# A change to a kernel

A Trainium2 kernel in Tile. Each change is traced through the code before it is run; then its result is given, and at the end why.

## The inputs

From the reference program:

~~~python
D_MODEL = 1024
BATCH = 1
SEQ = 512
DEPTH = 1
CHUNK = 64
CONV_WIDTH = 31
CONV_DIM = D_MODEL
RWKV_DIM = D_MODEL
RWKV_HEAD = 64
RWKV_HEADS = RWKV_DIM // RWKV_HEAD
DECAY_LORA = 64
AAA_LORA = 64
GATE_LORA = 128
D_FF = 4 * D_MODEL
N_BRANCH = 2
RMS_EPS = 1e-6
LN_EPS = 1e-5
GN_EPS = 64e-5
RWKV_COLS = 3 * RWKV_DIM + DECAY_LORA + AAA_LORA + GATE_LORA
IN_COLS = 2 * CONV_DIM + RWKV_COLS + N_BRANCH * D_MODEL
kernel_name = 'hybrid_conformer_rwkv7_adaln_block'
_first_inputs = setup_inputs
_narrow_inputs = setup_inputs
~~~

The reference program's inputs, by name, type and shape:

~~~text
x: float32 [1, 512, 1024]
c: float32 [1, 1024]
w_ada: float32 [1, 1024, 6144]
b_ada: float32 [1, 6144]
g_norm1: float32 [1, 1024]
w_in: float32 [1, 1024, 7424]
conv_w: float32 [1, 31, 1024]
conv_b: float32 [1, 1024]
conv_ln_g: float32 [1, 1024]
conv_ln_b: float32 [1, 1024]
w_conv_pw: float32 [1, 1024, 1024]
b_conv_pw: float32 [1, 1024]
rwkv_mix: float32 [1, 3328]
rwkv_w0: float32 [1, 1024]
rwkv_w2: float32 [1, 64, 1024]
rwkv_a0: float32 [1, 1024]
rwkv_a2: float32 [1, 64, 1024]
rwkv_g2: float32 [1, 128, 1024]
rwkv_k_k: float32 [1, 1024]
rwkv_k_a: float32 [1, 1024]
rwkv_r_k: float32 [1, 16, 64]
rwkv_gn_g: float32 [1, 1024]
rwkv_gn_b: float32 [1, 1024]
w_rwkv_o: float32 [1, 1024, 1024]
w_out: float32 [1, 1024, 1024]
g_norm2: float32 [1, 1024]
w_ff1: float32 [1, 1024, 4096]
w_ff2: float32 [1, 4096, 1024]
g_final: float32 [1024]
~~~

## The kernel

This version passes the check below. Parts that the changes do not touch are left out, as marked.

~~~python
from contextlib import ExitStack, contextmanager
import concourse.bass as bass
import concourse.tile as tile
from concourse import mybir
from concourse._compat import with_exitstack
F32 = mybir.dt.float32
F32R = mybir.dt.float32r
AF = mybir.ActivationFunctionType
ALU = mybir.AluOpType
AX = mybir.AxisListType
PSUM = bass.MemoryType.PSUM
P = 128
T = 512
D = 1024
KC = 8
C = 64
NCH = 8
TAPS = 31
WINDOWS = ("cccckk|rrgg", "vvcccckk|rrgg", "vvcccckk|rrgg", "vvggggg|ggggg")
STAGE, BELOW, STEPS = 4, 10, 2
OFF = 5
EARLY = 2
PAD = TAPS - 1
KAPPA = 0.6065306597126334
VEC = {}
_n = 0
for _name, _w in (
    ("c", 8), ("b_ada", 48), ("g_norm1", 8), ("conv_b", 8), ("ln_g", 8), ("ln_b", 8), ("b_pw", 8),
    ("mix", 26), ("w0", 8), ("a0", 8), ("k_k", 8), ("k_a", 8), ("r_k", 8), ("gn_g", 8), ("gn_b", 8),
    ("g_norm2", 8), ("g_final", 8), ("conv_w", 8 * TAPS),
):
    VEC[_name] = (_n, _w)
    _n += _w
NVEC = _n
CST = {}
# ... lines 36 to 39 left out
NCST = _n
@with_exitstack
def tile_block(ctx: ExitStack, tc: tile.TileContext, xT, vec, cst, x0, w_ada, w_in, w2a2, g2w,
               w_pw, w_o, w_out, w_ff1, w_ff2, out):
    nc = tc.nc
    sb = ctx.enter_context(tc.tile_pool(name="sb", bufs=1))
    pools = {}
    ps = ctx.enter_context(tc.tile_pool(name="ps", bufs=1, space=PSUM))
    dve, act, pool, pe = nc.vector, nc.scalar, nc.gpsimd, nc.tensor
    cnt = [0]
    def nm(s):
        cnt[0] += 1
        return f"{s}{cnt[0]}"
    @contextmanager
    def forward(section, g=0, shift=True):
        off = FORWARD[section][g]
        if not off:
            yield
            return
        with tc.high_priority(offset=off):
            a = tc.cur_priority
            yield
            n = tc.cur_priority - a
        if shift:
            tc.cur_priority += n
    A2 = {"BK", "Pt", "s4", "X", "tm", "TT", "kk", "w2t"}
    def t2k(shape=(P, T), dt=F32, tag="t2k", bufs=9):
        home = sb if tag == "t2k" else pools["A2" if tag in A2 else "A"]
        return home.tile(list(shape), dt, name=nm(tag), tag=tag, bufs=bufs)
    def b8(dt=F32, shape=(P, 4, T)):
        return sb.tile(list(shape), dt, name=nm("b8"), tag="b8", bufs=4)
    def g8(dt=F32, shape=(P, 4, T)):
        return pools["B"].tile(list(shape), dt, name=nm("g8"), tag="g8", bufs=8)
    def psum(tag, bufs, shape=(P, T), name=None):
        return ps.tile(list(shape), F32, name=nm(name or tag), tag=tag, bufs=bufs)
    def pmisc(shape=(P, T), name="misc"):
        return psum("misc", 2, shape, name)
    vt = sb.tile([P, NVEC], F32, name="vt")
    ct = sb.tile([P, NCST - P], F32, name="ct")
    def V(name, j=0, w=1):
        o = VEC[name][0] + j
        return vt[:, o:o + w]
    def K(name):
        o, w = CST[name]
        return ct[:, o:o + w]
    ident, gmask, blk32 = (K(n) for n in ("ident", "gmask", "blk32"))
    ones = sb.tile([P, P], F32, name="ones")
    pool.memset(ones, 1.0)
    cmask = sb.tile([P, T], F32, name="cmask")
# ... lines 89 to 91 left out
    cols = sb.tile([P, 136], F32, name="cols")
# ... lines 93 to 99 left out
    for i, e in enumerate((1e-6, 1e-5, 64e-5)):
        pool.memset(eps[:, i:i + 1], e)
    def weighted_sum(dst, terms, split=None):
        so_far, n = psum("acc", 1), len(terms)
        def add(i0, i1):
            for i in range(i0, i1):
                row, col = terms[i]
                if i == 0:
                    dve.tensor_scalar(so_far, row, col, None, ALU.mult)
                else:
                    dve.scalar_tensor_tensor(dst if i == n - 1 else so_far, row, col, so_far, ALU.mult, ALU.add)
        add(0, split or n)
        return lambda: add(split, n)
    def weighted_steps(dst, terms, base):
        so_far, n = psum("acc", 1), len(terms)
        for i, (row, col) in enumerate(terms):
            dve.scalar_tensor_tensor(dst if i == n - 1 else so_far, row, col, so_far if i else base, ALU.mult, ALU.add)
            yield 1
    def ada_sum(m, half, pieces, alloc):
        c0 = m * D + half * 512
        acc = sb.tile([P, 512], F32, name=nm("asum"), tag="asum", bufs=2)
        kc, rows = 0, []
        for n in pieces:
            wa = alloc(n)
            nc.sync.dma_start(wa, w_ada[kc * P:(kc + n) * P, c0:c0 + 512].rearrange("(k p) c -> p k c", p=P))
            rows += [(wa[:, i, :], csil[:, kc + i:kc + i + 1]) for i in range(n)]
            kc += n
        weighted_sum(acc, rows)
        return acc
    def ada_col(m, sums):
        pc = pmisc((P, 8))
        for half in range(2):
            for j in range(4):
                o = pc[:, half * 4 + j:half * 4 + j + 1]
                pe.matmul(o, sums[half][:, j * P:(j + 1) * P], ones[:, 0:1], start=True, stop=True)
        dve.tensor_tensor(ada[:, m * 8:m * 8 + 8], pc, V("b_ada", m * 8, 8), ALU.add)
    def rms_sum(src, ssum, kc):
        if kc == 0:
            act.activation(ssum, src, AF.Square)
        else:
            sq = sb.tile([P, T], F32, name=nm("nsq"), tag="nsq", bufs=2)
            act.activation(sq, src, AF.Square)
            dve.tensor_tensor(ssum, ssum, sq, ALU.add)
    def bcast_rows(dst, rows):
        for q in range(4):
            pe.matmul(dst[:, q * P:(q + 1) * P], e4[:, q, :], rows, start=True, stop=True)
    def rms_rows(pq, sq, start, stop):
        for q in range(4):
            pe.matmul(pq[32 * q:32 * q + 32, :], ones[:, 0:32], sq[:, q * P:(q + 1) * P], start=start, stop=stop,
                      tile_position=(0, 32 * q))
    def rms_finish(ssum, ei):
        pq = pmisc((P, P))
        rms_rows(pq, ssum, True, True)
        return rms_tail(pq, ei)
    def rms_tail(pq, ei):
        rt = sb.tile([P, P], F32, name=nm("nrm"), tag="nrm", bufs=1)
        act.activation(rt, pq, AF.Sqrt, scale=1.0 / D, bias=eps[:, ei:ei + 1])
        dve.reciprocal(rt, rt)
        pr = pmisc((P, T), "rmsb")
        bcast_rows(pr, rt)
        return pr
    def pair(al=None):
        t = [(al or b8)(F32R) for _ in range(2)]
        return lambda kc: t[kc // 4][:, kc % 4, :]
    last, last_low, dense_log = [None], [None], []
    def wload(src, r0, c0, own=None):
        raw = sb.tile([P, KC, P], F32, name=nm("raw"), tag="raw", bufs=2)
        nc.sync.dma_start(raw, src[r0:r0 + D, c0:c0 + P].rearrange("(k p) c -> p k c", p=P))
        wH, wL = ((own or sb).tile([P, KC, P], F32R, name=nm(n), tag="e" + n if own else n, bufs=2) for n in ("wH", "wL"))
        act.copy(wH, raw)
        last_low[0] = pool.tensor_tensor(wL, raw, wH, ALU.subtract)
        return wH, wL, raw
    def wmul(w, aH, aL):
        wH, wL, raw = w
        acc, steps = psum("mm", 3), []
        for kc in range(KC):
            steps.append(pe.matmul(acc, wH[:, kc, :], aH(kc), start=kc == 0, stop=False))
            steps.append(pe.matmul(acc, wH[:, kc, :], aL(kc), start=False, stop=False))
            steps.append(pe.matmul(acc, wL[:, kc, :], aH(kc), start=False, stop=kc == KC - 1))
        last[0] = steps[-1]
        dense_log.append(steps)
        return acc
    def dense(src, r0, c0, aH, aL):
        return wmul(wload(src, r0, c0), aH, aL)
    def after_dense():
        return tc.issue_after(last[0].ins)
    @contextmanager
    def amid(n, d=-1):
        with forward("amid", shift=False), tc.issue_after(dense_log[d][n].ins):
            yield
    def shift_mul(raw, col, eng):
        with tc.issue_after(last_low[0].ins):
            eng.tensor_tensor(raw, raw, col.unsqueeze(2).to_broadcast([P, KC, P]), ALU.mult)
        return raw
    def chunk_sum(raw):
        red = t2k((P, P))
        dve.reduce_sum(red, raw.rearrange("p k c -> p c k"), AX.X)
        return red
    def shift_col(dst, raw, col, eng):
        red = chunk_sum(shift_mul(raw, col, eng))
        with after_dense():
            pe.matmul(dst, red, ones[:, 0:1], start=True, stop=True)
    def w_in_block(c0):
        return dense(w_in, 0, c0, hH, hL)
    def shifted(acc, dst, j):
        act.activation(dst, acc, AF.Copy, scale=mix1[:, j:j + 1])
        dve.scalar_tensor_tensor(dst[:, 1:T], acc[:, 0:T - 1], V("mix", j), dst[:, 1:T], ALU.mult, ALU.add)
    stM = ExitStack()
    mid = stM.enter_context(tc.tile_pool(name="mid", bufs=1))
    st0 = ExitStack()
    start = st0.enter_context(tc.tile_pool(name="start", bufs=1))
    order = ExitStack()
    order.enter_context(tc.manual_schedule())
    xt = [start.tile([P, 4, T], F32, name=nm("xb"), tag="xb", bufs=2) for i in range(2)]
# ... lines 214 to 220 left out
    def wa_load(m, half, pieces, homes=()):
        c0, kc, r = m * D + half * 512, 0, []
        for n in pieces:
            wa = homes[kc // 4][:, kc % 4:kc % 4 + n] if homes else start.tile([P, n, 512], F32, name=nm("wa"), tag="wa", bufs=5)
            nc.sync.dma_start(wa, w_ada[kc * P:(kc + n) * P, c0:c0 + 512].rearrange("(k p) c -> p k c", p=P))
            r += [wa[:, i, :] for i in range(n)]
            kc += n
        return r
    def wa_sum(acc, rows, kcs):
        for kc in kcs:
            dve.scalar_tensor_tensor(acc, rows[kc], csil[:, kc:kc + 1], acc, ALU.mult, ALU.add)
    def wa_acc():
        return sb.tile([P, 512], F32, name=nm("asum"), tag="asum", bufs=2)
    def wa_cols(pc, w, col):
        for j in range(4):
            pe.matmul(pc[:, j:j + 1], w[:, j * P:(j + 1) * P], col, start=True, stop=True)
    def warm(n):
        t = psum("ch", 1)
        for i in range(n):
            pe.matmul(t[:, 0:P], ones, cmask[:, 0:P], start=True, stop=True)
    gal = lambda dt: start.tile([P, 4, T], dt, name=nm("g8"), tag="g8", bufs=4)
    gH, gL = pair(gal), pair(gal)
    early = [D, 0, D + P, P]
    ew = [tuple((sb if n < 2 and i < 2 else start).tile([P, KC, P], dt, name=nm("ew"), tag=tag if n < 2 and i < 2 else "e" + tag,
# ... lines 245 to 248 left out
    def early_load(half):
        for (wH, wL, raw), c0 in zip(ew, early):
            nc.sync.dma_start(raw[:, half * 4:half * 4 + 4], w_in[half * 512:half * 512 + 512, c0:c0 + P].rearrange("(k p) c -> p k c", p=P))
    def early_high(i, half):
        k = slice(half * 4, half * 4 + 4)
        act.copy(ew[i][0][:, k], ew[i][2][:, k])
    def early_low(i, half, eng):
        wH, wL, raw = ew[i]
        k = slice(half * 4, half * 4 + 4)
        eng.tensor_tensor(wL[:, k], raw[:, k], wH[:, k], ALU.subtract)
    def early_mul(i, kcs):
        (wH, wL, raw), acc = ew[i], eacc_p[i]
        for kc in kcs:
            pe.matmul(acc, wH[:, kc, :], gH(kc), start=kc == 0, stop=False)
            pe.matmul(acc, wL[:, kc, :], gH(kc), start=False, stop=False)
            last[0] = pe.matmul(acc, wH[:, kc, :], gL(kc), start=False, stop=kc == KC - 1)
    def early_rows(kc):
        for i in range(4):
            early_mul(i, (kc,))
    def scale(half, pcs):
        b, o = slice(8 + half * 4, 12 + half * 4), slice(half * 4, half * 4 + 4)
        for i, pc in enumerate(pcs):
            dve.tensor_tensor(ada[:, b], pc, ada[:, b] if i else V("b_ada", 8 + half * 4, 4), ALU.add)
        dve.scalar_tensor_tensor(G1[:, o], ada[:, b], 1.0, V("g_norm1", half * 4, 4), ALU.add, ALU.mult)
    def scaled_high(kc):
        act.activation(gH(kc), x0f(kc), AF.Copy, scale=G1[:, kc:kc + 1])
    def scaled_low(kc):
        dve.scalar_tensor_tensor(gL(kc), x0f(kc), G1[:, kc:kc + 1], gH(kc), ALU.mult, ALU.subtract)
    def normed(kc):
        pool.tensor_tensor(x0f(kc), x0f(kc), rs, ALU.mult)
    pq = pmisc((P, P))
    for kc in range(KC):
        sq = sb.tile([P, T], F32, name=nm("nsq"), tag="nsq", bufs=2)
# ... lines 282 to 343 left out
    blk = start.tile([P, P], F32, name="blk")
# ... lines 345 to 347 left out
    for i in range(4):
# ... lines 349 to 352 left out
        if i % 2:
            zp[i // 2] = mid.tile([P, PAD + T], F32, name=nm("z"), tag="z", bufs=3)
# ... lines 355 to 368 left out
    def h_row(kc):
        t = t2k()
        if kc % 2:
            act.activation(t, x0f(kc), AF.Identity, scale=G1[:, kc:kc + 1], bias=ada[:, kc:kc + 1])
        else:
            dve.tensor_scalar(t, x0f(kc), G1[:, kc:kc + 1], ada[:, kc:kc + 1], ALU.mult, ALU.add)
        rows.append(t)
    def low_rank_mul(i, kc):
        acc, (wH, wL, raw) = lacc[i], lw[i]
        pe.matmul(acc, wH[:, kc, :], hH(kc), start=kc == 0, stop=False)
        pe.matmul(acc, wL[:, kc, :], hH(kc), start=False, stop=False)
        last[0] = pe.matmul(acc, wH[:, kc, :], hL(kc), start=False, stop=kc == KC - 1)
# ... lines 381 to 395 left out
    blkr = mid.tile([P, P], F32R, name="blkr")
    act.copy(blkr, blk)
    xwa = t2k()
    sgx = mid.tile([P, T], F32, name="sgx")
    shifted(lacc[0], xwa, 24)
    act.activation(xwa[0:64, :], xwa[0:64, :], AF.Tanh)
    XW, XA = (mid.tile([P, T], F32R, name=n) for n in ("XW", "XA"))
# ... lines 403 to 413 left out
    csum = mid.tile([P, T], F32, name="csum")
    dram = ctx.enter_context(tc.tile_pool(name="dram", bufs=1, space=bass.MemoryType.DRAM))
    conv_d = [dram.tile([P, T], F32, name=f"conv{j}", tag=f"conv{j}") for j in range(KC)]
    queue, ready, zs = [], {}, [None] * KC
    anchor = [None]
    def pin(i):
        return tc.keep_in_program_order(i)
    def block(c0, done):
        wH, wL, raw = wload(w_in, 0, c0)
        acc = psum("mm", 3)
        for kc in range(KC):
            for n, (a_, b_) in enumerate(((wH, hH), (wH, hL), (wL, hH))):
                end = kc == KC - 1 and n == 2
                pin(pe.matmul(acc, a_[:, kc, :], b_(kc), start=kc == n == 0, stop=end))
                if end:
                    done(acc)
                yield
    def fill(n):
        while n and queue:
            name, gen = queue[0]
            if next(gen, gen) is gen:
                ready[name] = True
                queue.pop(0)
            else:
                n -= 1
    def need(name):
        while name not in ready:
            fill(1)
    def conv_in(p):
        sz = []
        def gate(acc):
            sz.append(t2k(tag="cv", bufs=2))
            act.activation(sz[0], acc, AF.Sigmoid)
        def times(acc):
            z = mid.tile([P, PAD + T], F32, name=nm("z"), tag="z", bufs=3)
            pool.memset(z[:, 0:PAD], 0.0)
            dve.tensor_tensor(z[:, PAD:], acc, sz[0], ALU.mult)
            set_z(p, z)
        return [((p, "b"), block(D + p * P, gate)), ((p, "z"), block(p * P, times))]
    def set_z(p, z):
        def taps():
            base = t2k(tag="co", bufs=2)
            w = lambda j: V("conv_w", p * TAPS + j)
            act.activation(base, z[:, 0:T], AF.Identity, scale=w(0), bias=V("conv_b", p))
            for j in range(1, OFF):
                t = sb.tile([P, T], F32, name=nm("nsq"), tag="nsq", bufs=2)
                act.activation(t, z[:, j:j + T], AF.Copy, scale=w(j))
                pool.tensor_tensor(base, base, t, ALU.add)
            yield 0
            o = csum if p == 0 else t2k(tag="co", bufs=2)
            yield from weighted_steps(o, [(z[:, j:j + T], w(j)) for j in range(OFF, TAPS)], base)
            nc.sync.dma_start(conv_d[p], o)
            if p:
                pool.tensor_tensor(csum, csum, o, ALU.add)
        taps_left.append(taps())
        next(taps_left[-1])
    taps_left = []
    def tap(n=1):
        for _ in range(n):
            while taps_left:
                if anchor[0] is None:
                    got = next(taps_left[0], 0)
                else:
                    with tc.issue_after(anchor[0]):
                        got = next(taps_left[0], 0)
                if got != 0:
                    break
                taps_left.pop(0)
    NB = 2
    yo_d = [dram.tile([P, T], F32, name=f"yo{j}", tag=f"yo{j}") for j in range(KC)]
    vb_d = [dram.tile([P, T], F32, name=f"vb{j}", tag=f"vb{j}") for j in range(KC)]
    def r3(ap):
        return ap.rearrange("p (c t) -> p c t", t=C)
    def atile(tag, shape, bufs=1):
        return pools["A2" if tag in A2 else "A"].tile(list(shape), F32, name=nm(tag), tag=tag, bufs=bufs)
    class Grp:
        pass
    def group(g):
        G = Grp()
        G.g, G.blocks = g, [g * NB + b for b in range(NB)]
        G.k, G.a, G.sg, G.sq, G.r, G.v, G.vb = ([None] * NB for _ in range(7))
        G.Pt, G.Pi, G.BK, G.kkn, G.kp, G.bonus = ([None] * NB for _ in range(6))
        return G
    def k_block(G, b):
        def done(acc):
            p = G.blocks[b]
            G.k[b] = t2k(tag="kk", bufs=2)
            shifted(acc, G.k[b], 8 + p)
            G.sq[b] = t2k()
            act.activation(G.sq[b], G.k[b], AF.Square, scale=V("k_k", p))
        return ("k", G.blocks[b]), block(R0 + D + G.blocks[b] * P, done)
    def r_block(G, b):
        def done(acc):
            G.r[b] = t2k()
            shifted(acc, G.r[b], G.blocks[b])
        return ("r", G.blocks[b]), block(R0 + G.blocks[b] * P, done)
    def v_block(G, b):
        def done(acc):
            G.v[b] = t2k()
            shifted(acc, G.v[b], 16 + G.blocks[b])
        return ("v", G.blocks[b]), block(R0 + 2 * D + G.blocks[b] * P, done)
    def low_rank(G, b):
        p = G.blocks[b]
        w2t = pools["A2"].tile([P, 2, P], F32, name=nm("w2t"), tag="w2t", bufs=1)
        nc.sync.dma_start(w2t, w2a2[:, :, p * P:(p + 1) * P])
        w2H = pools["A2"].tile([P, 2, P], F32R, name=nm("w2H"), tag="w2H", bufs=1)
        w2L = pools["A2"].tile([P, P], F32R, name=nm("w2L"), tag="w2L", bufs=1)
        act.copy(w2H, w2t)
        for i in range(2):
            o = slice(64 * i, 64 * i + 64)
            dve.tensor_tensor(w2L[o], w2t[o, i], w2H[o, i], ALU.subtract)
        pw, pa = pmisc(name="pw"), pmisc(name="pa")
        for i, (dst, X) in enumerate(((pw, XW), (pa, XA))):
            o = slice(64 * i, 64 * i + 64)
            pin(pe.matmul(dst, w2H[:, i], X, start=True, stop=False))
            pin(pe.matmul(dst, w2L[o], X[o], start=False, stop=True))
        G.sg[b], G.a[b] = t2k(), t2k()
        act.activation(G.sg[b], pw, AF.Sigmoid, bias=V("w0", p))
        act.activation(G.a[b], pa, AF.Sigmoid, bias=V("a0", p))
        dve.tensor_tensor_scan(G.sg[b], cmask, G.sg[b], 0.0, ALU.mult, ALU.add)
    def norms(G):
        pss = pmisc((P, NB, P), "ss")
        for b in range(NB):
            for q in range(4):
                pin(pe.matmul(pss[32 * q:32 * q + 32, b, :], blk32, G.sq[b][:, q * P:(q + 1) * P], start=True, stop=True,
                              tile_position=(0, 32 * q)))
        G.rn = t2k((P, NB, P), tag="rn", bufs=1)
        G.sqrt = act.activation(G.rn, pss, AF.Sqrt)
        dve.tensor_scalar(G.rn, G.rn, 1e-12, None, ALU.max)
        dve.reciprocal(G.rn, G.rn)
        G.PC = atile("PC", (P, NB, NCH), 2)
        for b in range(NB):
            Pt = G.Pt[b] = atile("Pt", (P, NCH, C + 1), 2)
            pool.memset(Pt[:, :, 0:1], 1.0)
            G.Pi[b] = t2k()
            with tc.issue_after(G.sqrt.ins):
                act.activation(Pt[:, :, 1:], r3(G.sg[b]), AF.Exp, scale=-KAPPA)
                act.activation(G.Pi[b], G.sg[b], AF.Exp, scale=KAPPA)
            pool.tensor_copy(G.PC[:, b, :], Pt[:, :, C])
    def decay_k(G, b):
        p, k, a = G.blocks[b], G.k[b], G.a[b]
        prn = pmisc(name="prn")
        for q in range(4):
            pin(pe.matmul(prn[:, q * P:(q + 1) * P], e4[:, q, :], G.rn[:, b, :], start=True, stop=True))
        kkn = G.kkn[b] = t2k()
        dve.scalar_tensor_tensor(kkn, k, V("k_k", p), prn, ALU.mult, ALU.mult)
        BK = G.BK[b] = atile("BK", (P, NCH, 3 * C), 2)
        ka = t2k()
        pool.tensor_tensor(ka, kkn, a, ALU.mult)
        dve.tensor_tensor(BK[:, :, C:2 * C], r3(ka), r3(G.Pi[b]), ALU.mult)
        act.activation(a, a, AF.Identity, scale=V("k_a", p), bias=ka1[:, p:p + 1])
        kp = G.kp[b] = t2k()
        pool.tensor_tensor(kp, k, a, ALU.mult)
        dve.tensor_tensor(BK[:, :, 0:C], r3(kp), r3(G.Pi[b]), ALU.mult)
        act.copy(BK[64:128, :, 2 * C:3 * C], BK[64:128, :, 0:C])
    def mul_ar(G, b):
        p, r = G.blocks[b], G.r[b]
        if b == 0:
            G.AR = atile("AR", (P, NB, NCH, 2 * C))
        dve.scalar_tensor_tensor(G.AR[:, b, :, 0:C], r3(G.kkn[b]), -1.0, G.Pt[b][:, :, 0:C], ALU.mult, ALU.mult)
        dve.tensor_tensor(G.AR[:, b, :, C:2 * C], r3(r), G.Pt[b][:, :, 1:], ALU.mult)
        dve.scalar_tensor_tensor(r, r, V("r_k", p), G.kp[b], ALU.mult, ALU.mult)
        rH, rL = t2k(dt=F32R), t2k(dt=F32R)
        act.copy(rH, r)
        pool.tensor_tensor(rL, r, rH, ALU.subtract)
        G.bonus[b] = rH, rL
    def transposed(G, b, cq):
        if b == cq == 0:
            G.bkT = atile("bkT", (P, NB, NCH, 2, C))
        pt = pmisc((P, 4, 2, C), "bkt")
        for i in range(4):
            pin(pe.transpose(pt[:, i].rearrange("p e t -> p (e t)"), G.BK[b][:, cq * 4 + i, 0:2 * C], ident))
        cs = slice(cq * 4, cq * 4 + 4)
        act.copy(G.bkT[:, b, cs, 0, :], pt[:, :, 0, :])
        act.copy(G.bkT[0:64, b, cs, 1, :], pt[64:128, :, 1, :])
        act.copy(G.bkT[64:128, b, cs, 1, :], pt[0:64, :, 1, :])
    def gram(G, b, e, cq):
        if b == e == cq == 0:
            G.G = atile("G", (P, NB, 2, NCH, P))
        pg = pmisc((P, 4, P), "pG")
        for i in range(4):
            c = cq * 4 + i
            pin(pe.matmul(pg[:, i, :], G.BK[b][64 * e:64 * e + 64, c, C * e:C * e + 2 * C],
                          G.AR[64 * e:64 * e + 64, b, c, :], start=True, stop=True))
        dve.tensor_tensor(G.G[:, b, e, cq * 4:cq * 4 + 4, :], pg,
                          gmask.unsqueeze(1).to_broadcast([P, 4, P]), ALU.mult)
    def values(G, b):
        if b == 0:
            G.UV = atile("UV", (P, NB, NCH, 2, C))
        v, p = G.v[b], G.blocks[b]
        pv = pmisc((P, 4, 2, C), "pv")
        for i in range(4):
            pin(pe.transpose(pv[:, i].rearrange("p e t -> p (e t)"), v[:, i * P:(i + 1) * P], ident))
        for par in range(2):
            for e in range(2):
                act.copy(G.UV[64 * e:64 * e + 64, b, par::2, e, :], pv[64 * par:64 * par + 64, :, e, :])
        rH, rL = G.bonus[b]
        pb = pmisc(name="bonus")
        pin(pe.matmul(pb, blkr, rH, start=True, stop=False))
        pin(pe.matmul(pb, blkr, rL, start=False, stop=True))
        dve.tensor_tensor(v, pb, v, ALU.mult)
        nc.sync.dma_start(vb_d[p], v)
    def products(G):
        for b in range(NB):
            need(("r", G.blocks[b]))
            mul_ar(G, b)
        for b in range(NB):
            for cq in range(2):
                transposed(G, b, cq)
                fill(3)
            for e in range(2):
                for cq in range(2):
                    gram(G, b, e, cq)
                fill(3)
    def group_solve(G):
        U = NB * NCH
        AD = atile("s4", (P, NB, NCH, 32), 2)
        for q in range(4):
            d, e = q % 2, 1 - q // 2
            act.copy(AD[32 * q:32 * q + 32], G.G[32 * q:32 * q + 32, :, e, :, 32 * d:32 * d + 32])
        tap(3)
        AT = atile("s4", (P, 32, 32), 2)
        anchor[0] = dve.transpose(AT, AD.rearrange("p b c t -> p t (b c)").unsqueeze(2).to_broadcast([P, 32, 2, U])).ins
        X = psum("Y", 1, (P, 32, 16))
        act.copy(X, xi)
        tmp = atile("tm", (P, 144))
        for s in range(31):
            n, w = 31 - s, s // 2 + 1
            tv = tmp[:, 0:n * w].rearrange("p (t c) -> p t c", c=w)
            dve.tensor_tensor(tv, AT[:, s + 1:32, s].unsqueeze(2).to_broadcast([P, n, w]),
                              X[:, s, 0:w].unsqueeze(1).to_broadcast([P, n, w]), ALU.mult)
            anchor[0] = dve.tensor_tensor(X[:, s + 1:32, 0:w], tv, X[:, s + 1:32, 0:w], ALU.add).ins
            if s % STEPS == STEPS - 1:
                tap()
        Xf = atile("s4", (P, 32, 16, 2), 2)
        act.copy(Xf[:, :, :, 0], X)
        dve.stream_shuffle(Xf[:, :, :, 1], Xf[:, :, :, 0], [(i + 16) % 32 for i in range(32)])
        Xv = Xf.rearrange("p t c h -> p t (c h)")
        T1 = atile("s4", (P, 32, 32), 2)
        dve.transpose(T1.rearrange("p u c -> p c u"), Xv.rearrange("p t c -> p c t"))
        TT = atile("TT", (P, 32, 32))
        anchor[0] = dve.transpose(TT.rearrange("p u t -> p t u"), Xv).ins
        for q in range(4):
            d, e = q % 2, 1 - q // 2
            act.copy(G.G[32 * q:32 * q + 32, :, e, :, 32 * d:32 * d + 32],
                     TT[32 * q:32 * q + 32, 0:U, :].rearrange("p (b c) t -> p b c t", b=NB))
        G.T1, G.TT = T1, TT
    def group_solve2(G):
        U = NB * NCH
        T1, TT = G.T1, G.TT
        W = atile("s4", (P, U, 32), 2)
        pw = pmisc((P, U, 32), "sW")
        px = pmisc((P, NB, NCH, 32), "sX")
        los = ((0, 1), (64, 0))
        for u in range(U):
            for lo, e in los:
                pin(pe.matmul(pw[lo + 32:lo + 64, u, :], G.G[lo:lo + 32, u // NCH, e, u % NCH, 32:64], T1[lo:lo + 32, u, :],
                          start=True, stop=True, tile_position=(lo, lo + 32)))
        for lo, e in los:
            act.copy(W[lo + 32:lo + 64], pw[lo + 32:lo + 64])
        fill(BELOW)
        for u in range(U):
            for lo, e in los:
                pin(pe.matmul(px[lo:lo + 32, u // NCH, u % NCH, :], W[lo + 32:lo + 64, u, :], TT[lo + 32:lo + 64, u, :],
                          start=True, stop=True, tile_position=(lo + 32, lo)))
        for lo, e in los:
            act.copy(G.G[lo:lo + 32, :, e, :, 32:64], px[lo:lo + 32])
    def group_chain(G, between):
        Y = atile("Yt", (P, NCH // 2, NB, 2, C))
        S = None
        heads = [(b, e) for b in range(NB) for e in range(2)]
        for c in range(NCH):
            pf = psum("ch", 1, (P, NB, C))
            for b, e in heads:
                lo, ot = 64 * e, 64 * (1 - e)
                if S is not None:
                    pin(pe.matmul(pf[ot:ot + 64, b, :], G.AR[lo:lo + 64, b, c, 0:C], S[lo:lo + 64, b, :],
                                  start=True, stop=False))
                pin(pe.matmul(pf[ot:ot + 64, b, :], G.G[lo:lo + 64, b, e, c, 0:C], G.UV[lo:lo + 64, b, c, e, :],
                              start=S is None, stop=True))
            Fs = atile("F", (P, NB, C), 2)
            act.copy(Fs, pf)
            if c in between:
                between[c]()
            fill(STAGE if c else BELOW)
            pu = psum("ch", 1, (P, NB, C))
            for b, e in heads:
                ot = 64 * (1 - e)
                pin(pe.matmul(pu[ot:ot + 64, b, :], G.G[ot:ot + 64, b, e, c, 0:C], Fs[ot:ot + 64, b, :],
                              start=True, stop=True))
            act.copy(G.UV[64:128, :, c, 0, :], pu[64:128])
            dve.tensor_copy(G.UV[0:64, :, c, 1, :], pu[0:64])
            fill(STAGE)
            if c < NCH - 1:
                pn = psum("ch", 1, (P, NB, C))
                for b, e in heads:
                    lo = 64 * e
                    pin(pe.matmul(pn[lo:lo + 64, b, :], G.bkT[:, b, c, e, :], G.UV[:, b, c, e, :], start=True, stop=True))
                Sn = atile("S", (P, NB, C), 2)
                pcb = G.PC[:, :, c].unsqueeze(2).to_broadcast([P, NB, C])
                if S is None:
                    dve.tensor_tensor(Sn, pn, pcb, ALU.mult)
                else:
                    sp = atile("sp", (P, NB, C))
                    dve.tensor_tensor(sp, pn, S, ALU.add)
                    dve.tensor_tensor(Sn, sp, pcb, ALU.mult)
            if c % 2 == 0:
                py = psum("Y", 1, (P, NB, 2, C))
            for b in range(NB):
                o = py[64 * (c % 2):64 * (c % 2) + 64, b]
                if c:
                    pin(pe.matmul(o, G.AR[:, b, c, C:2 * C], Sd[c % 3][:, b], start=True, stop=False))
                for e in range(2):
                    pin(pe.matmul(o[:, e, :], G.G[:, b, e, c, C:2 * C], G.UV[:, b, c, e, :], start=not c, stop=not c or e == 1))
            if c % 2:
                act.copy(Y[:, c // 2], py)
            if c < NCH - 1:
                S = Sn
                for e in range(2):
                    act.copy(Sd[(c + 1) % 3][64 * e:64 * e + 64, :, e, :], S[64 * e:64 * e + 64])
            tap(2)
        return Y
    def group_post(g, G, Y):
        N = NCH * NB
        Yv = Y.rearrange("p c b e i -> p (c b e) i")
        st = atile("st", (P, 4, N))
        dve.reduce_sum(st[:, 0, :], Yv, AX.X)
        dve.tensor_scalar(st[:, 0, :], st[:, 0, :], 1.0 / C, None, ALU.mult)
        dve.tensor_tensor(Yv, Yv, st[:, 0, :].unsqueeze(2).to_broadcast([P, N, C]), ALU.subtract)
        for i in range(0, N, N // 2):
            sq = t2k((P, N // 2, C))
            act.activation(sq, Yv[:, i:i + N // 2], AF.Square)
            dve.reduce_sum(st[:, 1, i:i + N // 2], sq, AX.X)
        act.activation(st[:, 2, :], st[:, 1, :], AF.Sqrt, scale=1.0 / C, bias=eps[:, 2:3])
        dve.reciprocal(st[:, 3, :], st[:, 2, :])
        dve.tensor_tensor(Yv, Yv, st[:, 3, :].unsqueeze(2).to_broadcast([P, N, C]), ALU.mult)
        yield
        for b in range(NB):
            p = g * NB + b
            o = t2k(tag="vb", bufs=2)
            nc.sync.dma_start(o, vb_d[p])
            G.vb[b] = o
            pt = pmisc(name="post")
            for c in range(NCH // 2):
                pin(pe.transpose(pt[:, c * P:(c + 1) * P], Y[:, c, b].rearrange("p e i -> p (e i)"), ident))
            dve.scalar_tensor_tensor(o, pt, V("gn_g", p), o, ALU.mult, ALU.add)
            fill(6)
            g2t = pools["A"].tile([P, P], F32, name=nm("g2t"), tag="g2t", bufs=1)
            nc.sync.dma_start(g2t, g2w[:, p * P:(p + 1) * P])
            pg = pmisc(name="g2")
            pin(pe.matmul(pg, g2t, sgx, start=True, stop=True))
            dve.scalar_tensor_tensor(o, o, V("gn_b", p), pg, ALU.add, ALU.mult)
            if g < 3:
                nc.sync.dma_start(yo_d[p], o)
    stA, stA2 = ExitStack(), ExitStack()
    pools["A"] = stA.enter_context(tc.tile_pool(name="rwkv", bufs=1))
    pools["A2"] = stA2.enter_context(tc.tile_pool(name="rwkv2", bufs=1))
    xi = pools["A2"].tile([P, 32, 16], F32, name="xi")
    nc.sync.dma_start(xi, x0.rearrange("p (t c) -> p t c", c=16))
    GT0 = R0 + 3 * D + 2 * P
    gate_d = [dram.tile([P, T], F32, name=f"gate{j}", tag=f"gate{j}") for j in range(16)]
    def gate_in(j):
        def done(acc):
            t = t2k(tag="cv", bufs=2)
            act.activation(t, acc, AF.Sigmoid)
            nc.sync.dma_start(gate_d[j], t)
        return ("g", j), block(GT0 + j * P, done)
    def gate_out(j):
        t = t2k()
        nc.sync.dma_start(t, gate_d[j])
        return t
    conv_blocks = iter([x for p in range(2, KC) for x in conv_in(p)])
    gates = iter(range(16))
    pending = {}
    def enqueue(items, G, Gn):
        count = {}
        for kind in items:
            b = count[kind] = count.get(kind, -1) + 1
            queue.append({"c": lambda: next(conv_blocks), "g": lambda: gate_in(next(gates)), "k": lambda: k_block(Gn, b),
                          "r": lambda: r_block(Gn, b), "v": lambda: v_block(G, b)}[kind]())
    Sd = [pools["A"].tile([P, NB, 2, C], F32, name=f"Sd{i}") for i in range(3)]
    for t in Sd:
        pool.memset(t, 0.0)
    G = group(0)
    queue += [f(G, b) for f in (k_block, r_block, v_block) for b in range(NB)]
    fill(62)
    pcol = pmisc((P, 4), "pcol")
    for i in range(4):
        pin(pe.matmul(pcol[:, i:i + 1], reds[i], ones[:, 0:1], start=True, stop=True))
        fill(3)
    ecol = cols[:, 112:116]
    act.copy(ecol, pcol)
    for p in range(2):
        act.activation(eacc[2 * p], eacc[2 * p], AF.Sigmoid, bias=ecol[:, 2 * p:2 * p + 1])
        za = eacc[2 * p + 1]
        dve.scalar_tensor_tensor(za, za, ecol[:, 2 * p + 1:2 * p + 2], eacc[2 * p], ALU.add, ALU.mult)
        set_z(p, zp[p])
    low_rank(G, 0)
    fill(6)
    low_rank(G, 1)
    tap(8)
    fill(10)
    norms(G)
    tap(8)
    fill(20)
    decay_k(G, 0)
    fill(6)
    decay_k(G, 1)
    tap(8)
    fill(24)
    products(G)
    need(("v", 1))
    post = None
    for g in range(4):
        solve, chain = WINDOWS[g].split("|")
        Gn = group(g + 1) if g < 3 else None
        enqueue(solve, G, Gn)
        group_solve(G)
        tap(4)
        if g:
            need(("v", G.blocks[1]))
        fill(12)
        for b in range(NB):
            values(G, b)
            tap(4)
            fill(12)
        if post:
            next(post, 0)
            tap(4)
        if g < 3:
            need(("k", Gn.blocks[0]))
            low_rank(Gn, 0)
            tap(4)
            need(("k", Gn.blocks[1]))
        else:
            need(("g", 10))
        enqueue(chain, G, Gn)
        fill(4)
        group_solve2(G)
        if g == 3:
            stA2.close()
        between = {}
        if g < 3:
            between = {0: lambda: low_rank(Gn, 1), 1: lambda: norms(Gn), 4: lambda: decay_k(Gn, 0), 5: lambda: decay_k(Gn, 1)}
        Y = group_chain(G, between)
        post = group_post(g, G, Y)
        if g < 3:
            products(Gn)
            next(post)
            G = Gn
    next(post)
    fill(30)
    next(post, 0)
    while queue:
        fill(1)
    tap(200)
    stC = ExitStack()
    cpool = stC.enter_context(tc.tile_pool(name="convh", bufs=1))
    yal = lambda dt: cpool.tile([P, 4, T], dt, name=nm("c8"), tag="c8", bufs=4)
    yH, yL = pair(yal), pair(yal)
    for j in range(KC):
        if j < 6:
            t = t2k()
            nc.sync.dma_start(t, yo_d[j])
        else:
            t = G.vb[j - 6]
        act.copy(yH(j), t)
        dve.tensor_tensor(yL(j), t, yH(j), ALU.subtract)
    adac = lambda n: cpool.tile([P, n, 512], F32, name=nm("adac"), tag="adac", bufs=2)
    cH, cL = pair(), pair()
    ct8 = []
    for j in range(KC):
        gt = t2k(tag="cv", bufs=2)
        nc.sync.dma_start(gt, gate_d[8 + j])
        acc = dense(w_o, 0, j * P, yH, yL)
        dve.tensor_tensor(gt, acc, gt, ALU.mult)
        nc.sync.dma_start(gate_d[8 + j], gt)
        if j == 1:
            with after_dense():
                pm = pmisc(name="mean")
                pe.matmul(pm, ones, csum, start=True, stop=True)
            mean = csum
            act.activation(mean, pm, AF.Copy, scale=1.0 / D)
            for i in range(KC):
                ct8.append(t2k())
                nc.sync.dma_start(ct8[i], conv_d[i])
        if j == 2:
            pq = pmisc((P, P))
        if j in (2, 3, 4, 5):
            for i in (2 * j - 4, 2 * j - 3):
                t = ct8[i]
                pool.tensor_tensor(t, t, mean, ALU.subtract)
                sq = sb.tile([P, T], F32, name=nm("nsq"), tag="nsq", bufs=2)
                act.activation(sq, t, AF.Square)
                with after_dense():
                    rms_rows(pq, sq, i == 0, i == KC - 1)
        if j == 6:
            plr = sb.tile([P, T], F32, name=nm("nsq"), tag="nsq", bufs=2)
            with after_dense():
                act.copy(plr, rms_tail(pq, 1))
            for i in range(KC):
                t = ct8[i]
                dve.tensor_tensor(t, t, plr, ALU.mult)
                act.activation(t, t, AF.Silu, scale=V("ln_g", i), bias=V("ln_b", i))
                act.copy(cH(i), t)
                dve.tensor_tensor(cL(i), t, cH(i), ALU.subtract)
        if j in (0, 2):
            if j == 0:
                sums = []
            sums.append(ada_sum(2, j // 2, (1,) * 8, adac))
        if j == 4:
            with after_dense():
                ada_col(2, sums)
            sums = [ada_sum(4, 0, (1,) * 8, adac)]
    stC.close()
    stA.close()
    stM.close()
    pools["B"] = ctx.enter_context(tc.tile_pool(name="late", bufs=1))
    adan = lambda n: pools["B"].tile([P, n, 512], F32, name=nm("adaw"), tag="adaw", bufs=2)
    mH, mL = pair(g8), pair(g8)
    x1t = [pools["B"].tile([P, 4, T], F32, name=nm("x1"), tag="x1", bufs=2) for i in range(2)]
    x1 = lambda j: x1t[j // 4][:, j % 4, :]
    for j in range(KC):
        gt, m1 = gate_out(j), gate_out(8 + j)
        acc = dense(w_pw, 0, j * P, cH, cL)
        dve.scalar_tensor_tensor(gt, acc, V("b_pw", j), gt, ALU.add, ALU.mult)
        dve.tensor_tensor(gt, gt, m1, ALU.add)
        act.copy(mH(j), gt)
        dve.tensor_tensor(mL(j), gt, mH(j), ALU.subtract)
        if j == 1:
            sums.append(ada_sum(4, 1, (4, 4), adan))
        if j == 3:
            with after_dense():
                ada_col(4, sums)
            dve.scalar_tensor_tensor(G2, ada[:, 32:40], 1.0, V("g_norm2", 0, 8), ALU.add, ALU.mult)
        if j == 4:
            sums = [ada_sum(3, 0, (4, 4), adan)]
        if j in (3, 6):
            i = j // 6
            nc.sync.dma_start(x1t[i], xT[i * 512:(i + 1) * 512].rearrange("(k p) t -> p k t", p=P))
    ssum = t2k()
    gH, gL = pair(g8), pair(g8)
    for j in range(KC):
        acc = dense(w_out, 0, j * P, mH, mL)
        dve.scalar_tensor_tensor(x1(j), acc, ada[:, 16 + j:17 + j], x1(j), ALU.mult, ALU.add)
        act.activation(gH(j), x1(j), AF.Copy, scale=G2[:, j:j + 1])
        dve.scalar_tensor_tensor(gL(j), x1(j), G2[:, j:j + 1], gH(j), ALU.mult, ALU.subtract)
        rms_sum(x1(j), ssum, j)
        if j == 1:
            sums.append(ada_sum(3, 1, (4, 4), adan))
        if j == 3:
            with after_dense():
                ada_col(3, sums)
            reds = []
            for f in range(EARLY):
                raw = pools["B"].tile([P, KC, P], F32, name=nm("kraw"), tag="kraw", bufs=EARLY)
                nc.sync.dma_start(raw, w_ff1[:, f * P:(f + 1) * P].rearrange("(k p) c -> p k c", p=P))
                reds.append(shift_mul(raw, ada[:, 24:32], pool))
    rH, rL = pair(g8), pair(g8)
    def relu2(f, src, bias=None):
        t = t2k()
        if bias is None:
            act.activation(t, src, AF.Relu)
        else:
            act.activation(t, src, AF.Relu, bias=bias)
        dve.tensor_tensor(t, t, t, ALU.mult)
        act.copy(rH(f), t)
        dve.tensor_tensor(rL(f), t, rH(f), ALU.subtract)
# ... lines 982 to 1028 left out
    for half in range(2):
        o = slice(half * 256, half * 256 + 256)
        acc = psum("mm", 3, (P, 256))
# ... lines 1032 to 1036 left out
        sq = sb.tile([P, 256], F32, name=nm("nsq"), tag="nsq", bufs=2)
        act.activation(sq, xo, AF.Square)
        pq = pmisc((P, 64))
        for src, at in ((ssum, half * 256), (sq, 0)):
# ... lines 1041 to 1043 left out
        rt = sb.tile([P, 64], F32, name=nm("nrm"), tag="nrm", bufs=1)
        act.activation(rt, pq, AF.Sqrt, scale=1.0 / D, bias=eps[:, 0:1])
# ... lines 1046 to 1057 left out
_INS = ["xT", "vec", "cst", "x0", "w_ada", "w_in", "w2a2", "g2w", "w_pw", "w_o", "w_out", "w_ff1", "w_ff2"]
# ... lines 1059 to 1061 left out
    def put(name, a):
        o, w = CST[name]
        c[:, o:o + w] = a
# ... lines 1065 to 1074 left out
def _layout(inputs):
    import numpy as np
    def col(a):
        return np.asarray(a).reshape(-1, P).T
    I = {k: np.asarray(v) for k, v in inputs.items()}
# ... lines 1080 to 1094 left out
def kernel(**inputs):
# ... lines 1096 to 1101 left out
    for name in _INS:
        a = np.ascontiguousarray(laid[name])
        arrays[f"in_{name}_dram"] = a
        args.append(nc.dram_tensor(f"in_{name}_dram", a.shape, mybir.dt.from_np(a.dtype), kind="ExternalInput").ap())
    args.append(nc.dram_tensor("out_0_dram", (D, T), F32, kind="ExternalOutput").ap())
# ... lines 1107 to 1111 left out
~~~

## The check

Each version is built for the chip and then run in the instruction-level simulator with its race detector on. The run must end, and the outputs must be finite and agree with the reference within bounds. A version can fail by a data race, a semaphore race, a deadlock, NaN or inf, wrong values, a read of memory that it has not written, or a refusal by the build. The simulator fills memory that was never written with NaN and refuses most reads of bytes that still belong to an earlier tile. Tile gives a tile its slot at its first write; tiles of one tag take their slots in the order in which the code first writes them, while other ready work may be reordered; a deadlock over slots is found when the kernel is built.

## Change 1, to the kernel above

~~~diff
--- before.py
+++ after.py
@@ -16,8 +16,9 @@
 C = 64
 NCH = 8
 TAPS = 31
-WINDOWS = ("cccckk|rrgg", "vvcccckk|rrgg", "vvcccckk|rrgg", "vvggggg|ggggg")
+WINDOWS = ("cccckk|rrg", "vvcccckk|rrgg", "vvcccckk|rrgg", "vvgggggg|ggggg")
 STAGE, BELOW, STEPS = 4, 10, 2
+URGENT = 600
 OFF = 5
 EARLY = 2
 PAD = TAPS - 1
@@ -539,6 +540,7 @@
                               tile_position=(0, 32 * q)))
         G.rn = t2k((P, NB, P), tag="rn", bufs=1)
         G.sqrt = act.activation(G.rn, pss, AF.Sqrt)
+    def decays(G):
         dve.tensor_scalar(G.rn, G.rn, 1e-12, None, ALU.max)
         dve.reciprocal(G.rn, G.rn)
         G.PC = atile("PC", (P, NB, NCH), 2)
@@ -559,11 +561,12 @@
         dve.scalar_tensor_tensor(kkn, k, V("k_k", p), prn, ALU.mult, ALU.mult)
         BK = G.BK[b] = atile("BK", (P, NCH, 3 * C), 2)
         ka = t2k()
-        pool.tensor_tensor(ka, kkn, a, ALU.mult)
+        eng = pool if G.g else dve
+        eng.tensor_tensor(ka, kkn, a, ALU.mult)
         dve.tensor_tensor(BK[:, :, C:2 * C], r3(ka), r3(G.Pi[b]), ALU.mult)
         act.activation(a, a, AF.Identity, scale=V("k_a", p), bias=ka1[:, p:p + 1])
         kp = G.kp[b] = t2k()
-        pool.tensor_tensor(kp, k, a, ALU.mult)
+        eng.tensor_tensor(kp, k, a, ALU.mult)
         dve.tensor_tensor(BK[:, :, 0:C], r3(kp), r3(G.Pi[b]), ALU.mult)
         act.copy(BK[64:128, :, 2 * C:3 * C], BK[64:128, :, 0:C])
     def mul_ar(G, b):
@@ -572,7 +575,9 @@
             G.AR = atile("AR", (P, NB, NCH, 2 * C))
         dve.scalar_tensor_tensor(G.AR[:, b, :, 0:C], r3(G.kkn[b]), -1.0, G.Pt[b][:, :, 0:C], ALU.mult, ALU.mult)
         dve.tensor_tensor(G.AR[:, b, :, C:2 * C], r3(r), G.Pt[b][:, :, 1:], ALU.mult)
-        dve.scalar_tensor_tensor(r, r, V("r_k", p), G.kp[b], ALU.mult, ALU.mult)
+    def bonus_parts(G, b):
+        r = G.r[b]
+        dve.scalar_tensor_tensor(r, r, V("r_k", G.blocks[b]), G.kp[b], ALU.mult, ALU.mult)
         rH, rL = t2k(dt=F32R), t2k(dt=F32R)
         act.copy(rH, r)
         pool.tensor_tensor(rL, r, rH, ALU.subtract)
@@ -692,7 +697,8 @@
                 pin(pe.matmul(pf[ot:ot + 64, b, :], G.G[lo:lo + 64, b, e, c, 0:C], G.UV[lo:lo + 64, b, c, e, :],
                               start=S is None, stop=True))
             Fs = atile("F", (P, NB, C), 2)
-            act.copy(Fs, pf)
+            with tc.high_priority(offset=URGENT):
+                act.copy(Fs, pf)
             if c in between:
                 between[c]()
             fill(STAGE if c else BELOW)
@@ -701,22 +707,26 @@
                 ot = 64 * (1 - e)
                 pin(pe.matmul(pu[ot:ot + 64, b, :], G.G[ot:ot + 64, b, e, c, 0:C], Fs[ot:ot + 64, b, :],
                               start=True, stop=True))
-            act.copy(G.UV[64:128, :, c, 0, :], pu[64:128])
-            dve.tensor_copy(G.UV[0:64, :, c, 1, :], pu[0:64])
+            with tc.high_priority(offset=URGENT):
+                act.copy(G.UV[64:128, :, c, 0, :], pu[64:128])
+                dve.tensor_copy(G.UV[0:64, :, c, 1, :], pu[0:64])
             fill(STAGE)
+            if c < NCH - 1 and S is not None:
+                sp = atile("sp", (P, NB, C))
+                for b in range(NB):
+                    act.activation(sp[:, b], S[:, b], AF.Copy, scale=G.PC[:, b, c:c + 1])
             if c < NCH - 1:
                 pn = psum("ch", 1, (P, NB, C))
                 for b, e in heads:
                     lo = 64 * e
                     pin(pe.matmul(pn[lo:lo + 64, b, :], G.bkT[:, b, c, e, :], G.UV[:, b, c, e, :], start=True, stop=True))
                 Sn = atile("S", (P, NB, C), 2)
-                pcb = G.PC[:, :, c].unsqueeze(2).to_broadcast([P, NB, C])
-                if S is None:
-                    dve.tensor_tensor(Sn, pn, pcb, ALU.mult)
-                else:
-                    sp = atile("sp", (P, NB, C))
-                    dve.tensor_tensor(sp, pn, S, ALU.add)
-                    dve.tensor_tensor(Sn, sp, pcb, ALU.mult)
+                with tc.high_priority(offset=URGENT):
+                    if S is None:
+                        anchor[0] = dve.tensor_tensor(Sn, pn, G.PC[:, :, c].unsqueeze(2).to_broadcast([P, NB, C]), ALU.mult).ins
+                    else:
+                        for b in range(NB):
+                            anchor[0] = dve.scalar_tensor_tensor(Sn[:, b], pn[:, b], G.PC[:, b, c:c + 1], sp[:, b], ALU.mult, ALU.add).ins
             if c % 2 == 0:
                 py = psum("Y", 1, (P, NB, 2, C))
             for b in range(NB):
@@ -731,7 +741,7 @@
                 S = Sn
                 for e in range(2):
                     act.copy(Sd[(c + 1) % 3][64 * e:64 * e + 64, :, e, :], S[64 * e:64 * e + 64])
-            tap(2)
+            tap(2 if G.g < 3 else 4)
         return Y
     def group_post(g, G, Y):
         N = NCH * NB
@@ -747,6 +757,10 @@
         act.activation(st[:, 2, :], st[:, 1, :], AF.Sqrt, scale=1.0 / C, bias=eps[:, 2:3])
         dve.reciprocal(st[:, 3, :], st[:, 2, :])
         dve.tensor_tensor(Yv, Yv, st[:, 3, :].unsqueeze(2).to_broadcast([P, N, C]), ALU.mult)
+        g2 = []
+        for b in range(NB):
+            g2.append(t2k((P, P)))
+            nc.sync.dma_start(g2[b], g2w[:, (g * NB + b) * P:(g * NB + b + 1) * P])
         yield
         for b in range(NB):
             p = g * NB + b
@@ -758,10 +772,8 @@
                 pin(pe.transpose(pt[:, c * P:(c + 1) * P], Y[:, c, b].rearrange("p e i -> p (e i)"), ident))
             dve.scalar_tensor_tensor(o, pt, V("gn_g", p), o, ALU.mult, ALU.add)
             fill(6)
-            g2t = pools["A"].tile([P, P], F32, name=nm("g2t"), tag="g2t", bufs=1)
-            nc.sync.dma_start(g2t, g2w[:, p * P:(p + 1) * P])
             pg = pmisc(name="g2")
-            pin(pe.matmul(pg, g2t, sgx, start=True, stop=True))
+            pin(pe.matmul(pg, g2[b], sgx, start=True, stop=True))
             dve.scalar_tensor_tensor(o, o, V("gn_b", p), pg, ALU.add, ALU.mult)
             if g < 3:
                 nc.sync.dma_start(yo_d[p], o)
@@ -811,40 +823,37 @@
     low_rank(G, 0)
     fill(6)
     low_rank(G, 1)
-    tap(8)
     fill(10)
     norms(G)
-    tap(8)
-    fill(20)
+    fill(12)
+    decays(G)
+    fill(12)
     decay_k(G, 0)
     fill(6)
     decay_k(G, 1)
-    tap(8)
-    fill(24)
+    fill(26)
     products(G)
-    need(("v", 1))
+    post = None
     post = None
     for g in range(4):
         solve, chain = WINDOWS[g].split("|")
         Gn = group(g + 1) if g < 3 else None
         enqueue(solve, G, Gn)
         group_solve(G)
-        tap(4)
-        if g:
-            need(("v", G.blocks[1]))
+        for b in range(NB):
+            bonus_parts(G, b)
+        need(("v", G.blocks[1]))
         fill(12)
         for b in range(NB):
             values(G, b)
-            tap(4)
             fill(12)
         if post:
             next(post, 0)
-            tap(4)
         if g < 3:
             need(("k", Gn.blocks[0]))
             low_rank(Gn, 0)
-            tap(4)
             need(("k", Gn.blocks[1]))
+            low_rank(Gn, 1)
         else:
             need(("g", 10))
         enqueue(chain, G, Gn)
@@ -854,7 +863,7 @@
             stA2.close()
         between = {}
         if g < 3:
-            between = {0: lambda: low_rank(Gn, 1), 1: lambda: norms(Gn), 4: lambda: decay_k(Gn, 0), 5: lambda: decay_k(Gn, 1)}
+            between = {0: lambda: norms(Gn), 1: lambda: decays(Gn), 3: lambda: decay_k(Gn, 0), 5: lambda: decay_k(Gn, 1)}
         Y = group_chain(G, between)
         post = group_post(g, G, Y)
         if g < 3:
@@ -889,25 +898,24 @@
         dve.tensor_tensor(gt, acc, gt, ALU.mult)
         nc.sync.dma_start(gate_d[8 + j], gt)
         if j == 1:
+            act.activation(csum, csum, AF.Copy, scale=1.0 / D)
             with after_dense():
-                pm = pmisc(name="mean")
-                pe.matmul(pm, ones, csum, start=True, stop=True)
-            mean = csum
-            act.activation(mean, pm, AF.Copy, scale=1.0 / D)
+                mean = psum("Y", 1, name="mean")
+                pe.matmul(mean, ones, csum, start=True, stop=True)
             for i in range(KC):
                 ct8.append(t2k())
                 nc.sync.dma_start(ct8[i], conv_d[i])
         if j == 2:
             pq = pmisc((P, P))
-        if j in (2, 3, 4, 5):
-            for i in (2 * j - 4, 2 * j - 3):
+        if j in (2, 3, 4):
+            for i in range(3 * j - 6, min(3 * j - 3, KC)):
                 t = ct8[i]
-                pool.tensor_tensor(t, t, mean, ALU.subtract)
+                dve.tensor_tensor(t, t, mean, ALU.subtract)
                 sq = sb.tile([P, T], F32, name=nm("nsq"), tag="nsq", bufs=2)
                 act.activation(sq, t, AF.Square)
                 with after_dense():
                     rms_rows(pq, sq, i == 0, i == KC - 1)
-        if j == 6:
+        if j == 5:
             plr = sb.tile([P, T], F32, name=nm("nsq"), tag="nsq", bufs=2)
             with after_dense():
                 act.copy(plr, rms_tail(pq, 1))
@@ -921,7 +929,7 @@
             if j == 0:
                 sums = []
             sums.append(ada_sum(2, j // 2, (1,) * 8, adac))
-        if j == 4:
+        if j == 6:
             with after_dense():
                 ada_col(2, sums)
             sums = [ada_sum(4, 0, (1,) * 8, adac)]
@@ -942,7 +950,7 @@
         dve.tensor_tensor(mL(j), gt, mH(j), ALU.subtract)
         if j == 1:
             sums.append(ada_sum(4, 1, (4, 4), adan))
-        if j == 3:
+        if j == 4:
             with after_dense():
                 ada_col(4, sums)
             dve.scalar_tensor_tensor(G2, ada[:, 32:40], 1.0, V("g_norm2", 0, 8), ALU.add, ALU.mult)
~~~

### Trace

1. The hunks in order.
 - WINDOWS: g=0 chain "rrgg" becomes "rrg", g=3 solve gains a "g". URGENT is a new priority offset.
 - `norms` is split and `decays` takes the second half (tags `PC`, `Pt`, t2k).
 - `decay_k`: group 0's products move from pool to dve.
 - `mul_ar` is split and `bonus_parts` allocates `rH, rL` (t2k) later.
 - Chain: priorities, a per-block scaled `sp`, a fused `Sn`, `anchor[0]` on the state update, `tap(4)` in group 3.
 - `group_post`: two t2k tiles `g2` replace `g2t`.
 - Start: three `tap(8)` go and the fills change.
 - Group loop: every `tap(4)` goes, `low_rank(Gn, 1)` moves ahead of the chain, `between` is renumbered.
 - Tail: the mean goes to PSUM tag `Y`, squares run over j=2..4, the variance at j=5, `ada_col` calls later.

2. WINDOWS. The c items number 4+4+4=12, which is six p values times two. The g items number 1+2+2+6+5=16, matching `range(16)`. Before `need(("g", 10))` there are 1+2+2+6=11 of them, indices 0 to 10, so index 10 exists.

3. Start fills. Each block yields 24 times. 62+12+6+10+12+12+6+26=146, and six blocks need 144, so all six are done before `products`. Does `decays` read `G.rn` after its write? `norms(G)` precedes it in both places. `G.PC` is made in `decays`, and its first reader is the chain.

4. t2k has 9 slots.
 - Group 0: at `decay_k(G, 1)`, when kp1 is written, the live tiles are r0, r1, v0, kkn0, kp0, a1, Pi1, kkn1, kp1: nine, with ka already read. It fits.
 - After `mul_ar`: r0, r1, v0, v1, kp0, kp1. `bonus_parts` adds two (eight), then r0 and kp0 go.
 - Chain: at `decay_k(Gn, 1)` about eight.
 - Group 1: r, kp and g2 in pairs make six, `rH, rL` make eight, and the v pair later makes eight.

 The t2k tag does not block.

5. Chain arithmetic. Old: (pn + S)·PC. New: sp = S·PC, Sn = pn·PC + sp. These are equal apart from rounding. `G.PC[:, b, c:c+1]` is a [P,1] operand, legal as an activation scale and as a vector scalar. `scalar_tensor_tensor` reads one PSUM tensor, `pn`. `sp` is written whenever S is not None and c<7, the same condition as its read.

6. Tail. `mean` is in PSUM and is read by dve, which may read it; pool no longer does. Tags misc 2, acc 1, mm 3, ch 1, Y 1 make eight banks as before. The square indices are 0-2, 3-5, 6-7, with start at 0 and stop at 7.

7. Removed taps. Which work did they advance? Each `set_z` writes `base = t2k(tag="co", bufs=2)` and reads the `z` tile (bufs=3). Each tap then issues one of 26 steps (`range(OFF, TAPS)` = 5..30). Step 1 reads `base` and takes the one `acc` bank. Step 26 writes `o`, for p>0 another `co` tile, and ends `so_far`. With T taps in total, p0 ends at 26, p1 starts at 27 and ends at 52, and p2 starts at 53 (the finished generator is popped within the same tap).

8. Passing version, as calibration. Start 24, solve 3+15=18, then 4, values 4+4: T=54 before z2 is complete. By then o1 has been written (52), and its DMA and pool add issued (53). base2 and base3 then take two free slots. p2's step 1 frees base2's slot, and o2 uses it. That closes.

9. New version, group 0. `set_z(0)` and `set_z(1)` put base0 and base1 in both `co` slots. No tap runs until `group_solve`: `tap(3)` plus one at s=1,3,...,29, which is 15. T=18, so p0 is at step 18 and p1 has not started.

10. Queue "cccckk": gate2 (24), z2 (48), gate3 (72), z3 (96), k (120), k (144). The three `fill(12)` give 36, with no tap between. `need(("k", Gn.blocks[0]))` runs on through 120, so z2 and z3 both call `set_z` at T=18. In code order the `co` first writes are base0, base1, base2, base3, and only then o1 at T=52.

11. Does z3 already stop? z0, z1, z2 hold the three `z` slots, so z3 waits for p0's step 26. Those steps come at the ends of c=0..3 (T=20,22,24,26). The anchors are Sn operations, whose pinned matmuls follow z3's block. z3's own matmuls need only one of three `mm` banks, and the later k and r blocks can use the other two. So p0 can end and z3 gets z0's slot. No stop here.

12. `co` slots after that. base2 took base0's slot (freed by p0's step 1). base3 takes base1's, freed by p1's step 1 at T=27. Now base2 and base3 fill both slots, and p1 goes on to step 25. Its step 26 writes o1, which needs a `co` slot. Which can be freed? base2 is last read by p2's step 1, which writes a new `so_far`: `psum("acc", 1)`. That bank belongs to p1's `so_far` until p1's step 26. base3 waits still longer, for p3's step 1.

13. The cycle: o1 needs a slot from base2; base2 needs p2's step 1; that needs the `acc` bank; the bank needs p1's step 26; that is the write of o1. Could o1 overtake base3? Tiles of one tag are first written in code order, and base3 comes first. Could p0 help? Its `o` is `csum`, outside the tag. `tap(200)` comes later and only adds steps behind the same one.

14. Weighing. T=52 is reached in group 1's solve (18+16+18=52), so the stop lies on the ordinary path and no reordering of ready work avoids it. The other hunks close. The unseen start lines cannot insert a tap, because `tap` and `taps_left` are defined in printed code after the omitted start parts, and the path from there on to the stop in group 1's solve is printed. The forecast is a slot deadlock over `co` and `acc`, found at build.

Verdict before the run: it deadlocks (chance of passing: 4 in 100).

### Result

The version deadlocked.

~~~text
DeadlockException: Deadlock detected!
Tile z402_2401 (needed by I-2402, InstMemset from kernel.py::450) is waiting for a slot of tag 'z' of pool 'mid' (bufs=3); all of that tag's slots are held by z209_1267, z224_1348, z73_455.
Tile Pt675_3960 (needed by I-3961, InstMemset from kernel.py::549) is waiting for a slot of tag 'Pt' of pool 'rwkv2' (bufs=2); all of that tag's slots are held by Pt476_2787, Pt478_2793.
Tile co318_1863 (needed by I-2196, InstTensorScalarPtr from kernel.py::117) is waiting for a slot of tag 'co' of pool 'rwkv' (bufs=2); all of that tag's slots are held by co210_1270, co225_1351.
Tile w2H645_3772 (needed by I-3774, InstTensorCopy from kernel.py::522) is waiting for a slot of tag 'w2H' of pool 'rwkv2' (bufs=1); all of that tag's slots are held by w2H636_3726.
Tile AR540_3163 (needed by I-3165, InstTensorTensor from kernel.py::577) is waiting for a slot of tag 'AR' of pool 'rwkv' (bufs=1); all of that tag's slots are held by AR342_2005.
Tile acc472_2770 (needed by I-2771, InstTensorScalarPtr from kernel.py::117) is waiting for a slot of tag 'acc' of pool 'ps' (bufs=1); all of that tag's slots are held by acc319_1864.
Tile cv527_3085 (needed by I-3086, InstActivation from kernel.py::790) is waiting for a slot of tag 'cv' of pool 'rwkv' (bufs=2); all of that tag's slots are held by cv390_2334, cv413_2453.
Tile mm532_3101 (needed by I-3102, InstMatmult from kernel.py::428) is waiting for a slot of tag 'mm' of pool 'ps' (bufs=3); all of that tag's slots are held by mm394_2342, mm417_2461, mm503_2931.
Tile wH580_3433 (needed by I-3435, InstTensorCopy from kernel.py::170) is waiting for a slot of tag 'wH' of pool 'sb' (bufs=2); all of that tag's slots are held by wH530_3097, wH575_3399.
Tile raw592_3513 (needed by I-3514, InstDMACopy from kernel.py::168) is waiting for a slot of tag 'raw' of pool 'sb' (bufs=2); all of that tag's slots are held by raw579_3431, raw584_3465.
[cut]
~~~

## Trying a fix

Steps 9 to 13 found it: co318 is o1, blocked by base2 and base3 (co210, co225), while acc472 waits on acc319. The message is cut. Later groups slip likewise, so a repair must restore the tap schedule before z3 to z7; another `co` buffer would not suffice.

~~~diff
--- before.py
+++ after.py
@@ -824,6 +824,8 @@
     fill(6)
     low_rank(G, 1)
+    tap(8)
     fill(10)
     norms(G)
+    tap(8)
     fill(12)
     decays(G)
@@ -832,4 +834,5 @@
     fill(6)
     decay_k(G, 1)
+    tap(8)
     fill(26)
     products(G)
@@ -841,4 +844,5 @@
         enqueue(solve, G, Gn)
         group_solve(G)
+        tap(4)
         for b in range(NB):
             bonus_parts(G, b)
@@ -847,10 +851,13 @@
         for b in range(NB):
             values(G, b)
+            tap(4)
             fill(12)
         if post:
             next(post, 0)
+            tap(4)
         if g < 3:
             need(("k", Gn.blocks[0]))
             low_rank(Gn, 0)
+            tap(4)
             need(("k", Gn.blocks[1]))
             low_rank(Gn, 1)
~~~

T becomes 54 before z3, then 104, 108, 158 and 162 before z4 to z7. The needed counts, with the output's DMA issued, are 53, 79, 105, 131 and 157, so each base comes after the output that must precede it. No tile or buffer is added. `t2k` still peaks at nine, and the new bonus, `g2` and early `low_rank` tiles fit by count. A hidden fault in the priorities or the moved tail remains the main risk. Chance of passing: 87 in 100.

The patched version passed the check.

The run confirms that the restored taps end the slot wait, and the check found no second fault; it was not run on a chip. The patch cures the fault but gives up part of the change: all seven `tap` calls it removed return. The needed counts given before the run are two too low from z4 on. Taps 53 and 54 come before z2 is set and so advance no step of p2, whose first step is tap 55. The counts are 53, 81, 107, 133 and 159, and the taps before z3 to z7 still reach them. No run tested them singly, nor that "another `co` buffer would not suffice". That a repair "must restore the tap schedule" was not shown either. If `weighted_steps` wrote its result into `base`, which only its first step reads, a sum would need no second `co` slot and this cycle would go; but the later groups' waits for `z` slots were not worked out.

## Why change 1 failed

Tile keeps the first writes of one tag in code order, so a tile needed to finish one sum must not stand behind as many tiles that only later sums can release as the tag has slots. That is the stated slot order. Before the change, 24+18+4+4+4=54 taps came before the fourth z, so p=1's sum had ended at 52, and its output's DMA had been issued at 53, before base3 was written.

On a chip. The build stops while the instructions are being ordered, so no program exists and nothing reaches a chip.

The trace in hindsight. The real cause was reached; steps 9 to 13 decided it, and their counts hold: 18 taps before z2 and z3, p0's end at tap 26, p1's at 52.

Step 11 left to argument whether z3 could get its slot; the message settles it by listing z224 beside z209 and z73 as holders. Step 7's start of p2 at tap 53 holds for the changed version, where z2 is set by then; in the passing version p2 starts at tap 55. Step 8 closed the passing version only for group 0 and did not count the later groups, where z4 to z7 need the same care. Step 14's claim about unseen start lines rested on where `tap` and `taps_left` are defined. The failing run could not test the whole t2k count of step 4; the patched version, which leaves those allocations as they were, passed.

To carry over. When calls that advance a generator are removed or moved, recount how far each generator has got when the next one takes its first tile. If a generator takes a second slot of the same tag only at its last step, check that later generators' first tiles do not come before it in numbers that fill the tag.
